# A change to a kernel

A Trainium2 kernel in raw Bass. Each change is traced through the code before it is run; then its result is given, and at the end why.

## The inputs

From the reference program:

~~~python
D_MODEL = 1024
BATCH = 1
SEQ = 1024
DEPTH = 2
GRID_W = 64
CTX_LEN = 256
D_MIX = 2 * D_MODEL
SSD_HEADS = 16
SSD_HEAD_DIM = 64
SSD_WIDTH = SSD_HEADS * SSD_HEAD_DIM
SSD_GROUPS = 4
SSD_HPG = SSD_HEADS // SSD_GROUPS
SSD_STATE = 128
SSD_GN = SSD_GROUPS * SSD_STATE
SSD_XBC = SSD_WIDTH + 2 * SSD_GN
SSD_DT = 2 * SSD_HEADS
SSD_CHUNK = 128
SHORT_CONV = 3
DIFF_HEADS = 4
DIFF_DIM = 64
DIFF_WIDTH = DIFF_HEADS * 2 * DIFF_DIM
DIFF_SCALE = DIFF_DIM ** -0.5
Q_BLOCK = 128
ROPE_BASE = 10000.0
ROPE_FREQS = DIFF_DIM // 4
HY_WIDTH = D_MIX - SSD_WIDTH - DIFF_WIDTH
HY_ORDER = 2
HY_BANDS = 16
HY_EMB = 1 + 2 * HY_BANDS
HY_HIDDEN = 64
HY_DECAY_FAST = 0.3
HY_DECAY_SLOW = 1.5
HY_DECAY_TARGET = 1e-2
HY_MIN_DECAY = math.log(HY_DECAY_TARGET) / HY_DECAY_SLOW
HY_MAX_DECAY = math.log(HY_DECAY_TARGET) / HY_DECAY_FAST
IN_SIZES = (SSD_WIDTH, SSD_XBC, SSD_DT, DIFF_WIDTH, DIFF_WIDTH, DIFF_WIDTH, DIFF_WIDTH, 3 * HY_WIDTH, HY_WIDTH)
N_IN = sum(IN_SIZES)
~~~

The reference program's inputs, by name, type and shape:

~~~text
x: float32 [1, 1024, 1024]
c: float32 [1, 1024]
ctx: float32 [1, 256, 1024]
c_ctx: float32 [1024]
w_ada: float32 [2, 1024, 3072]
b_ada: float32 [2, 3072]
w_in: float32 [2, 1024, 7200]
ssd_conv_w: float32 [2, 3, 2048]
ssd_conv_b: float32 [2, 2048]
ssd_dt_bias: float32 [2, 2, 16]
ssd_a_log: float32 [2, 2, 16]
ssd_d: float32 [2, 16]
ssd_norm_w: float32 [2, 1024]
diff_lambda: float32 [2, 4, 64]
hy_conv_w: float32 [2, 3, 1536]
hy_conv_b: float32 [2, 1536]
hy_w1: float32 [2, 33, 64]
hy_b1: float32 [2, 64]
hy_w2: float32 [2, 64, 64]
hy_b2: float32 [2, 64]
hy_w3: float32 [2, 64, 2048]
hy_b3: float32 [2, 2048]
hy_freq: float32 [2, 64]
hy_bias: float32 [2, 2, 512]
w_out: float32 [2, 2048, 1024]
ln_g: float32 [2, 1024]
ln_b: float32 [2, 1024]
~~~

## The kernel

This version passes the check below. Parts that the changes do not touch are left out, as marked.

~~~python
import math
from contextlib import ExitStack, contextmanager
import numpy as np
import concourse.bass as bass
from concourse import mybir
F32 = mybir.dt.float32
F32R = mybir.dt.float32r
ACT = mybir.ActivationFunctionType
ALU = mybir.AluOpType
AX = mybir.AxisListType
P = 128
D = 1024
# ... lines 13 to 23 left out
ORDER = 2
# ... lines 25 to 113 left out
def stage(nc, *names):
    with ExitStack() as ctx:
        sems = [ctx.enter_context(nc.semaphore(n)) for n in names]
        yield ctx, sems
        nums = sorted(s.num for s in sems)
# ... lines 119 to 124 left out
def sb(nc, ctx, name, shape, dtype=F32):
    return ctx.enter_context(nc.sbuf_tensor(name, list(shape), dtype))
def ps(nc, ctx, name, cols):
    return ctx.enter_context(nc.psum_tensor(name, [P, cols], F32))
# ... lines 129 to 131 left out
def norm_stage(nc, tag, u_hi, u_lo, ident, src_lat, src_ctx, c, c_ctx, w_ada, b_ada, mod_dram):
    NCH = 3 * D // GW
    with stage(nc, tag + "c_in", tag + "wada0", tag + "wada1", tag + "bada", tag + "cond_ready",
               tag + "mod_mm", tag + "mod_ready", tag + "modT_mm", tag + "modT_ready",
               tag + "h_in_ctx", tag + "h_in_lat0", tag + "h_in_lat1", tag + "var_ready", tag + "std_ready", tag + "xn_ready",
               tag + "xT_ready", tag + "hi_ready", tag + "u_ready", tag + "lo_ready", tag + "dve_step", tag + "stored") as (ctx, sems):
        (c_in, wada0, wada1, bada, cond_ready, mod_mm, mod_ready, modT_mm, modT_ready, h_in_ctx, h_in_lat0, h_in_lat1, var_ready,
         std_ready, xn_ready, xT_ready, hi_ready, u_ready, lo_ready, dve_step, stored) = sems
# ... lines 140 to 153 left out
        with nc.Block() as block:
            @block.sync
            def _(sp):
                with nc.allow_non_contiguous_dma(reason="two vectors onto the partitions"):
                    sp.dma_start(cond[:, :, 0], c_ctx.rearrange("(k p) -> p k", p=P)).then_inc(c_in, 16)
                    sp.dma_start(cond[:, :, 1], c[0].rearrange("(k p) -> p k", p=P)).then_inc(c_in, 16)
                sp.dma_start(xn[:, 0:CT], src_ctx.rearrange("(t p) n -> p t n", p=P)).then_inc(h_in_ctx, 16)
                for half, h_in in enumerate((h_in_lat0, h_in_lat1)):
                    t = 4 * half
                    sp.dma_start(xn[:, CT + t:CT + t + 4], src_lat[t * P:(t + 4) * P].rearrange("(t p) n -> p t n", p=P)).then_inc(h_in, 16)
                sp.dma_start(ba[:, :], b_ada.partition_broadcast(2)).then_inc(bada, 16)
                for j in range(NCH):
                    if j >= 2:
                        sp.wait_ge(mod_mm, j - 1)
                    sp.dma_start(wa[:, j % 2], w_ada[:, j * GW:(j + 1) * GW].rearrange("(k p) n -> p k n", p=P)).then_inc(wada[j % 2], 16)
                sp.wait_ge(mod_ready, NCH)
                sp.dma_start(mod_dram, mod[:, 2 * D:3 * D]).then_inc(stored, 16)
                sp.wait_ge(stored, 16)
            @block.scalar
            def _(act):
                act.wait_ge(c_in, 32)
                act.activation(cond[:], cond[:], ACT.Silu).then_inc(cond_ready, 1)
                for t in range(TT):
                    act.wait_ge(var_ready, t + 1)
                    act.activation(mv[:, t, 2:3], mv[:, t, 1:2], ACT.Sqrt).then_inc(std_ready, 1)
                act.wait_ge(modT_ready, 1)
                n = 0
                for b in batches:
                    for k in range(KD):
                        act.wait_ge(xT_ready, n + 1)
                        w = len(b) * P
                        scale = modT[:, KD + k, (b[0] >= CT):(b[0] >= CT) + 1]
                        shift = modT[:, k, (b[0] >= CT):(b[0] >= CT) + 1]
                        x = px[:, (n % 4) * BANK:(n % 4) * BANK + w]
                        act.activation(u_hi[:, k, b[0] * P:b[0] * P + w], x, ACT.Identity, scale=scale, bias=shift).then_inc(hi_ready, 1)
                        if n >= 4:
                            act.wait_ge(lo_ready, n - 3)
                        act.activation(u[:, n % 4, 0:w], x, ACT.Identity, scale=scale, bias=shift).then_inc(u_ready, 1)
                        n += 1
            @block.vector
            def _(dve):
# ... lines 195 to 230 left out
            @block.tensor
            def _(pe):
                pe.wait_ge(cond_ready, 1)
                for j in range(NCH):
                    pe.wait_ge(wada[j % 2], 16 * (j // 2 + 1))
                    if j >= 2:
                        pe.wait_ge(mod_ready, j - 1)
                    for k in range(KD):
                        mm = pe.matmul(pm[0:2, (j % 2) * BANK:(j % 2 + 1) * BANK], cond[:, k], wa[:, j % 2, k], start=(k == 0), stop=(k == KD - 1))
                    mm.then_inc(mod_mm, 1)
                pe.wait_ge(mod_ready, NCH)
                for k in range(2 * KD):
                    mm = pe.transpose(pT[:, 2 * k:2 * k + 2], mod[:, k * P:(k + 1) * P], ident[0:2, 0:2])
                mm.then_inc(modT_mm, 1)
                n = 0
                for b in batches:
                    pe.wait_ge(xn_ready, b[-1] + 1)
                    for k in range(KD):
                        if n >= 4:
                            pe.wait_ge(u_ready, n - 3)
                        for i, t in enumerate(b):
                            mm = pe.transpose(px[:, (n % 4) * BANK + i * P:(n % 4) * BANK + (i + 1) * P], xn[:, t, k * P:(k + 1) * P], ident[:, :])
                        mm.then_inc(xT_ready, 1)
                        n += 1
def filter_work(chunks, pieces):
# ... lines 256 to 267 left out
    for c, (J, o, q, tok) in enumerate(chunks + [(0, 0, 0, 0)]):
# ... lines 269 to 271 left out
        for s in range(max(J, J_prev) // 2):
            if s < J // 2:
                put("PE", "E", c, s, 0.9, ("ACT", "S", 1, pieces - 1), ("DVE", "W", 0, 0), *([("DVE", "E", c, s - 1)] if s else []))
                put("DVE", "E", c, s, 1.5 if s == 0 else 0.8, ("PE", "E", c, s), ("SP", "DEC", c - o, 0))
                put("ACT", "Q", c, s, 0.7, ("DVE", "E", c, s))
                put("POOL", "A", c, s, 1.6, ("ACT", "Q", c, s))
# ... lines 278 to 286 left out
        if J:
            put("PE", "N", c, 0, 0.5, ("POOL", "A", c, J // 2 - 1))
            put("ACT", "RS", c, 0, 3.4, ("PE", "N", c, 0))
            for lvl, cost in enumerate((4.9, 5.4, 3.3, 2.5, 1.7) if J == 8 else (1.6,)):
                put("DVE", "B", c, lvl, cost, *([("SP", "ST", prev, 0)] if c else []))
    return work, needs
POINTS = 4
def weave(tiles, n_rope, chunks, pieces):
    work, needs = filter_work(chunks, pieces)
    slots = {e: [[] for _ in range(len(tiles) + 1)] for e in work}
    slots["PE"] = [[[] for _ in range(POINTS)] for _ in range(len(tiles) + 1)]
# ... lines 298 to 324 left out
    for m, (on_pe, on_dve, on_act) in enumerate(tiles):
        for p in range(POINTS):
# ... lines 327 to 331 left out
            for _ in range(2):
# ... lines 333 to 348 left out
def project_stage(nc, tag, u_hi, u_lo, w_in, runs, convs, swap_d, cos_d, sin_d, tri, feat_d, decay_d, filters, w1_d, b1_d, w2_d, b2_d, w3_d, b3_d, freq_d, bias_d):
    CW = P
    n_taps = sum(bias.shape[0] // P for _, bias in convs)
# ... lines 352 to 368 left out
    with stage(nc, tag + "w0_in", tag + "w1_in", tag + "tables_in", tag + "w_rounded", tag + "w_split", tag + "pad_ready", tag + "acc_ready", tag + "acc_free",
               tag + "swapped", tag + "conv_step", tag + "finished", tag + "silu_done", tag + "ctx_copied", tag + "qk_rounded", tag + "qk_split",
               tag + "stored0", tag + "stored1", tag + "mlp_in", tag + "w3_in", tag + "mat_in", tag + "dec_in", tag + "bias_in", tag + "mlp_mm", tag + "mlp_step", tag + "sin_done",
               tag + "w_step", tag + "e_mm", tag + "e_ready", tag + "fixed", tag + "squared", tag + "sq_added", tag + "norm_mm", tag + "norm_step", tag + "dft_step", tag + "r_ready",
               tag + "k_mm", tag + "k_read", tag + "skip_added", tag + "k_step", tag + "k_stored") as (ctx, sems):
        (w0_in, w1_in, tables_in, w_rounded, w_split, pad_ready, acc_ready, acc_free, swapped, conv_step, finished, silu_done, ctx_copied, qk_rounded, qk_split,
         stored0, stored1, mlp_in, w3_in, mat_in, dec_in, bias_in, mlp_mm, mlp_step, sin_done, w_step, e_mm, e_ready, fixed, squared, sq_added, norm_mm, norm_step, dft_step, r_ready,
         k_mm, k_read, skip_added, k_step, k_stored) = sems
# ... lines 377 to 395 left out
        R = sb(nc, ctx, tag + "R", [P, 8, 2, 2 * CW])
        Tm = sb(nc, ctx, tag + "Tm", [P, 16, 2 * CW])
# ... lines 398 to 404 left out
        spare = R[:].rearrange("p j a n -> p (j a n)")
# ... lines 406 to 412 left out
        with nc.Block() as block:
            @block.sync
            def _(sp):
                def filter_load(kind, a):
# ... lines 417 to 430 left out
                    elif kind == "BI":
                        J, o, q, tok = chunks[a]
                        sp.wait_ge(r_ready, a + 1)
# ... lines 434 to 467 left out
            @block.gpsimd
            def _(pool):
                def filter_sum(c, s):
                    J, o, q, tok = chunks[c]
                    x = turns_before[c] + s
                    if x == 0:
                        pool.wait_ge(stored0, 16 * (n_rope // 2))
                        pool.wait_ge(stored1, 16 * (n_rope // 2))
                    pool.wait_ge(squared, x + 1)
                    if s == 0:
                        if c:
                            pool.wait_ge(norm_mm, c)
                        pool.tensor_tensor(sum_sq, sq[:, 0:2 * CW], sq[:, 2 * CW:4 * CW], ALU.add).then_inc(sq_added, 2)
                    else:
                        for half in range(2):
                            pool.wait_ge(sq_added, 2 * x + half)
                            pool.tensor_tensor(sum_sq, sum_sq, sq[:, half * 2 * CW:(half + 1) * 2 * CW], ALU.add).then_inc(sq_added, 1)
                pool.wait_ge(pad_ready, 1)
                for m in range(NT):
                    for item, c, s in slots["POOL"][m]:
                        filter_sum(c, s)
                    pool.wait_ge(w_in_sem[m % 2], 16 * (m // 2 + 1))
                    if m >= 2:
                        pool.wait_ge(acc_ready, m - 1)
                    pool.tensor_tensor(w_hi[:, m % 2], wt[:, m % 2], zero[:].unsqueeze(2).to_broadcast([P, KD, P]), ALU.add).then_inc(w_rounded, 1)
                    pool.wait_ge(w_rounded, m + 1)
                    pool.tensor_tensor(w_lo[:, m % 2], wt[:, m % 2], w_hi[:, m % 2], ALU.subtract).then_inc(w_split, 1)
                for item, c, s in slots["POOL"][NT]:
                    filter_sum(c, s)
            @block.tensor
            def _(pe):
# ... lines 499 to 534 left out
                def spectra(c, s):
                    J, o, q, tok = chunks[c]
                    x = turns_before[c] + s
                    if s == 0:
                        pe.wait_ge(mat_in, 16 * (1 + (J != chunks[0][0])))
                        pe.wait_ge(norm_step, 2 * c + 1)
                        pe.wait_ge(r_ready, c + 1)
                    else:
                        pe.wait_ge(k_read, x)
                    for kk in range(2):
                        k = 2 * s + kk
                        for e in range(2):
                            out, cols = S1[:, (2 * kk + e) * CW:(2 * kk + e + 1) * CW], slice(e * CW, (e + 1) * CW)
                            if e and k == 0:
                                pe.matmul(out, mats[:, 4 * J], R[:, 0, 0, cols], start=True, stop=False)
                                pe.matmul(out, mats[:, 4 * J + 1], R[:, 0, 0, 0:CW], start=False, stop=False)
                            else:
                                pe.matmul(out, mats[:, 4 * k + 2 * e], R[:, k, 0, cols], start=True, stop=False)
                            mm = pe.matmul(out, mats[:, 4 * k + 2 * e + 1], R[:, k, 1, cols], start=False, stop=True)
# ... lines 554 to 589 left out
            @block.scalar
            def _(act):
# ... lines 592 to 611 left out
                def filter_act(kind, a, b):
                    if kind == "S":
                        sine(a, b)
                    elif kind == "Q":
# ... lines 616 to 658 left out
            @block.vector
            def _(dve):
                do = Steps(dve, dft_step)
                levels = {}
# ... lines 663 to 702 left out
                def transform(c, lvl):
                    J, o, q, tok = chunks[c]
                    if lvl == 0:
# ... lines 706 to 712 left out
                        levels[c] = butterfly_levels(do, J, eo[:], R, Tm)
                    next(levels[c])
                    if lvl == (4 if J == 8 else 0):
                        dve.sem_inc(r_ready, 1)
# ... lines 717 to 785 left out
def v_dt_stage(nc, tag, u_hi, u_lo, w_in, tri, ident, dt_bias, a_log, v_d, las_d, small):
    to_end, whole, grow = (small[:, i] for i in range(3))
    H2 = 2 * HEADS
    with stage(nc, tag + "wv_in", tag + "wdt_in", tag + "wdt_split", tag + "wv_rounded", tag + "wv_split", tag + "vec_in", tag + "v_mm", tag + "v_copied", tag + "v_out", tag + "dt_mm", tag + "dt_copied", tag + "dtT_mm",
               tag + "dve_step", tag + "act_step", tag + "la_mm", tag + "la_ready", tag + "laT_mm", tag + "laT_ready", tag + "ldt_step", tag + "la_out") as (ctx, sems):
        wv_in, wdt_in, wdt_split, wv_rounded, wv_split, vec_in, v_mm, v_copied, v_out, dt_mm, dt_copied, dtT_mm, dve_step, act_step, la_mm, la_ready, laT_mm, laT_ready, ldt_step, la_out = sems
# ... lines 792 to 812 left out
        flat = "p t h -> p (t h)"
        lam = pl[:, 0:N].rearrange("p (t h) -> p t h", h=H2)
        end = pl[:, BANK:BANK + N].rearrange("p (t h) -> p t h", h=H2)
        with nc.Block() as block:
            @block.sync
            def _(sp):
                with nc.allow_non_contiguous_dma(reason="128 columns of w_in"):
                    sp.dma_start(wdt[:], w_in[:, DT0:DT0 + P].rearrange("(k p) n -> p k n", p=P)).then_inc(wdt_in, 16)
                sp.dma_start(bias[:], dt_bias.rearrange("a h -> (a h)").partition_broadcast(P)).then_inc(vec_in, 16)
                sp.dma_start(alog[:], a_log.rearrange("a h -> (a h)").partition_broadcast(P)).then_inc(vec_in, 16)
                sp.dma_start(wv[:], w_in[:, V0:V0 + HYW].rearrange("(k p) n -> p k n", p=P)).then_inc(wv_in, 16)
                sp.wait_ge(laT_ready, 3)
                sp.dma_start(las_d.rearrange("a h t -> h a t"), laS[:].bitcast(F32)).then_inc(la_out, 16)
                sp.wait_ge(la_out, 16)
            @block.tensor
            def _(pe):
# ... lines 829 to 858 left out
            @block.gpsimd
            def _(pool):
                pool.wait_ge(wv_in, 16)
                for k in range(0, KD):
                    pool.tensor_copy(wv_s[0][:, k], wv[:, k]).then_inc(wv_rounded, 1)
                    pool.wait_ge(wv_rounded, k + 1)
                    pool.tensor_tensor(wv_s[1][:, k], wv[:, k], wv_s[0][:, k], ALU.subtract).then_inc(wv_split, 1)
            @block.scalar
            def _(act):
                act.wait_ge(vec_in, 32)
                act.activation(alog[:], alog[:], ACT.Exp).then_inc(act_step, 1)
                act.wait_ge(dve_step, 2)
                act.activation(tmp[:, 1], tmp[:, 1], ACT.Exp, scale=-1.0).then_inc(act_step, 1)
                act.wait_ge(act_step, 2)
                act.activation(tmp[:, 1], tmp[:, 1], ACT.Ln, bias=1.0).then_inc(act_step, 1)
                act.wait_ge(ldt_step, 1)
                act.activation(ldt[:].rearrange(flat), ldt[:].rearrange(flat), ACT.Ln).then_inc(ldt_step, 1)
                for t in range(TT):
                    act.wait_ge(v_mm, t + 1)
                    act.activation(vb[:, t], pv[:, (t % 2) * BANK:(t % 2 + 1) * BANK], ACT.Copy).then_inc(v_copied, 1)
                    act.wait_ge(v_copied, t + 1)
                    act.dma_start(v_d[t * P:(t + 1) * P], vb[:, t]).then_inc(v_out, 16)
                act.wait_ge(dve_step, 8)
                act.activation(to_end.rearrange(flat), to_end.rearrange(flat), ACT.Exp).then_inc(act_step, 1)
                act.activation(whole.rearrange(flat), pl[:, BANK:BANK + N], ACT.Exp).then_inc(act_step, 1)
                act.activation(grow, la, ACT.Exp)
                act.wait_ge(v_out, 16 * TT)
            @block.vector
            def _(dve):
# ... lines 888 to 904 left out
                dve.tensor_tensor(dt.rearrange(flat), tmp[:, 1], tmp[:, 2], ALU.add).then_inc(dve_step, 1)
# ... lines 906 to 909 left out
                dve.tensor_scalar(ldt[:].rearrange(flat), dt.rearrange(flat), 1e-37, None, ALU.max).then_inc(ldt_step, 1)
# ... lines 911 to 923 left out
                dve.tensor_tensor(to_end.rearrange(flat), to_end.rearrange(flat), dt.rearrange(flat), ALU.mult).then_inc(dve_step, 1)
R2 = math.sqrt(0.5)
C1, C3 = math.cos(math.pi / 8), math.cos(3 * math.pi / 8)
class Steps:
    def __init__(self, engine, sem):
        self.engine, self.sem, self.n = engine, sem, 0
    def add(self, out, a, b):
        self.engine.tensor_tensor(out, a, b, ALU.add).then_inc(self.sem, 1)
        self.n += 1
    def sub(self, out, a, b):
        self.engine.tensor_tensor(out, a, b, ALU.subtract).then_inc(self.sem, 1)
        self.n += 1
    def scale(self, out, a, s):
        self.engine.tensor_scalar(out, a, s, None, ALU.mult).then_inc(self.sem, 1)
        self.n += 1
    def axpy(self, out, s, a, b, op=ALU.add):
        self.engine.scalar_tensor_tensor(out, a, s, b, ALU.mult, op).then_inc(self.sem, 1)
# ... lines 941 to 947 stand in the diff
        return R[:, k, 1]
    if J == 2:
        do.add(r(0), u[:, 0], u[:, 1])
        do.sub(w(0), u[:, 0], u[:, 1])
        do.scale(R[:, 1], u[:, 0:2], 1.0)
        do.level()
        yield
        return
# ... lines 956 to 964 stand in the diff
    do.sub(r(4), s[:, 0], s[:, 2])
    do.sub(w(4), s[:, 1], s[:, 3])
    do.add(Tm[:, 14:16], s[:, 0:2], s[:, 2:4])
    do.sub(r(2), d[:, 1], d[:, 3])
    do.add(w(2), d[:, 1], d[:, 3])
    do.axpy(r(1), R2, a2, u[:, 0])
    do.axpy(r(3), -R2, a2, u[:, 0])
    do.axpy(w(1), R2, b2, u[:, 4])
# ... lines 973 to 977 left out
    do.level()
    yield
    do.add(r(0), Tm[:, 14], Tm[:, 15])
    do.sub(w(0), Tm[:, 14], Tm[:, 15])
# ... lines 982 to 987 left out
    do.level()
# ... lines 989 to 991 left out
    do.sub(r(7), r(1), Tm[:, 10])
    do.sub(r(5), r(3), Tm[:, 9])
    do.sub(w(7), Tm[:, 12], w(1))
    do.sub(w(5), Tm[:, 13], w(3))
    do.level()
    yield
    do.add(r(1), r(1), Tm[:, 10])
    do.add(r(3), r(3), Tm[:, 9])
    do.add(w(1), Tm[:, 12], w(1))
    do.add(w(3), Tm[:, 13], w(3))
    do.level()
    yield
# ... lines 1004 to 1010 stand in the diff
        return Q[:, k, 1]
    def t(i):
        return Tm[:, i]
    if J == 2:
        do.add(t(0), q(0), v(0))
        do.sub(t(1), q(0), v(0))
        do.level()
        yield
        do.add(y[:, 0:2], Tm[:, 0:2], Q[:, 1])
        do.level()
        yield
        return
    for at, k in ((0, 1), (4, 3), (10, 2)):
        do.add(Tm[:, at:at + 2], Q[:, k], Q[:, 8 - k])
        do.sub(Tm[:, at + 2:at + 4], Q[:, k], Q[:, 8 - k])
    do.add(t(8), q(0), v(0))
    do.sub(t(9), q(0), v(0))
    do.level()
    yield
    do.add(Q[:, 0], Tm[:, 8:10], Q[:, 4])
    do.sub(Q[:, 1], Tm[:, 8:10], Q[:, 4])
    do.scale(t(14), t(12), R2)
    do.add(q(2), t(0), t(4))
    do.sub(v(2), t(3), t(7))
    do.sub(q(3), t(0), t(4))
# ... lines 1036 to 1040 left out
    do.level()
# ... lines 1042 to 1049 left out
    do.sub(y[:, 4], q(0), t(10))
    do.add(y[:, 2], q(1), t(13))
    do.sub(y[:, 6], q(1), t(13))
    do.add(t(0), q(3), v(3))
    do.sub(t(4), v(3), q(3))
    do.level()
    yield
    do.add(t(1), q(7), t(15))
    do.sub(t(2), t(15), q(7))
    do.add(t(3), v(7), t(5))
    do.sub(t(6), t(5), v(7))
    do.add(y[:, 1], v(0), t(8))
    do.sub(y[:, 5], v(0), t(8))
    do.add(y[:, 3], v(1), t(9))
    do.sub(y[:, 7], v(1), t(9))
    do.add(y[:, 0], y[:, 0], q(2))
    do.add(y[:, 4], y[:, 4], v(2))
    do.axpy(y[:, 2], R2, t(0), y[:, 2])
# ... lines 1068 to 1078 stand in the diff
        pass
TURN_IN = {0: (1,), 1: (2, 3), 2: (4,), 3: (5,), 4: (6,), 5: (7,), 6: (8,), 7: (9,), 8: (10,), 9: (11,), 10: (12,), 11: (13,), 12: (14,), 13: (15,)}
FIRST_STEP = 3
def matrix_block(k, i):
    return i if k == 0 else 4 + 3 * (k - 1) + (0, 1, 1, 2)[i]
def attention_hyena_stage(nc, tag, layer, first_tile, ident, lam_vecs, qk_d, v_d, gate_d, hp_d, kf_d, fwd_d, inv_d, o_d):
    tiles = list(range(first_tile, TT))
    nq = len(tiles)
    t0 = first_tile * P
    units = [(h, q) for h in range(AH) for q in tiles]
    NU = len(units)
    J = LAT // P
    phases = [(c, o) for pair in (0, 2) for o in range(ORDER) for c in (pair, pair + 1)]
    NS = 4 * len(phases)
    rows_in = [(x, c, half) for x, c in ((0, 0), (0, 1), (1, 0), (1, 1), (0, 2), (1, 2), (0, 3), (1, 3)) for half in range(2)]
    NI = max(NU + 4, FIRST_STEP + NS + 2)
    def keys(q):
        return CTX if q < CT else T
# ... lines 1097 to 1102 stand in the diff
    before = [sum(batches[:n]) for n in range(NU + 1)]
    with stage(nc, tag + "lam_in", tag + "s00_in", tag + "s01_in", tag + "s10_in", tag + "s11_in", tag + "v0_in", tag + "v1_in",
               tag + "lam_step", tag + "lam_exp", tag + "scored", tag + "maxed", tag + "exped", tag + "mix_step", tag + "mixed", tag + "turned",
               tag + "turned_copied", tag + "pv_done", tag + "squared", tag + "log_done", tag + "rms_ready", tag + "scaled", tag + "o_turned",
# ... lines 1107 to 1117 stand in the diff
        q_s = sb(nc, ctx, tag + "q", [P, 2, 2, T], F32R)
        k_hi = sb(nc, ctx, tag + "k_hi", [P, 2, 2, T], F32R)
        k_lo = sb(nc, ctx, tag + "k_lo", [P, 2, 2, T], F32R)
        g_s = sb(nc, ctx, tag + "g", [P, 2, T])
        v_s = sb(nc, ctx, tag + "v", [P, 2, TT, P])
        prob = sb(nc, ctx, tag + "prob", [P, 3, T])
        mix = sb(nc, ctx, tag + "mix", [P, 2, T])
        mixT = sb(nc, ctx, tag + "mixT", [P, TT, P])
# ... lines 1126 to 1141 left out
        R = sb(nc, ctx, tag + "R", [P, 2, J, 2, P])
        Tm = sb(nc, ctx, tag + "Tm", [P, 16, P])
# ... lines 1144 to 1152 left out
        def flat(buf, c):
            return buf[:, c].rearrange("p j n -> p (j n)")
        with nc.Block() as block:
            @block.sync
            def _(sp):
# ... lines 1158 to 1175 left out
                def load_spectra(n):
                    p, s = divmod(n, 4)
                    c, o = phases[p]
                    if n >= 2:
                        sp.wait_ge(y_ready, n - 1)
                    sp.dma_start(K[:, n % 2], kf_d[o][:, 4 * s:4 * s + 4, P * c:P * (c + 1)]).then_inc(k_in[n % 2], 16)
                    if s == 0:
                        sp.dma_start(kn[:], kf_d[o][:, 2 * J, P * c:P * (c + 1)]).then_inc(kn_in, 16)
                sp.dma_start(flat(u, 0), chunk_rows(0)).then_inc(u_in[0], 16)
                sp.dma_start(lv[:], lam_vecs.partition_broadcast(P)).then_inc(lam_in, 16)
                load(0)
                sp.dma_start(fwd[:], fwd_d).then_inc(mats_in, 16)
                sp.dma_start(flat(u, 1), chunk_rows(1)).then_inc(u_in[1], 16)
                for n in range(2):
                    load_spectra(n)
                sp.dma_start(inv[:], inv_d).then_inc(mats_in, 16)
                for c in range(2):
                    sp.dma_start(flat(x, c), chunk_rows(4 + c)).then_inc(x_in[c], 16)
                load(1)
                for c in range(2, 4):
                    sp.dma_start(flat(u, c), chunk_rows(c)).then_inc(u_in[c], 16)
                    sp.dma_start(flat(x, c), chunk_rows(4 + c)).then_inc(x_in[c], 16)
                for i in range(NI):
# ... lines 1199 to 1202 left out
                    if back_at >= 0 and back_at % 4 == 0 and back_at // 4 < len(phases):
                        p = back_at // 4
                        c, o = phases[p]
                        if o == 0:
                            sp.wait_ge(z_step, c + 1)
                            sp.dma_start(flat(x, c), chunk_rows(8 + c)).then_inc(x_in[c], 16)
                        else:
                            sp.wait_ge(out_ready, c + 1)
                            sp.dma_start(o_d[1536 + P * c:1536 + P * (c + 1), CTX:T], flat(u, c)).then_inc(hy_stored, 16)
# ... lines 1212 to 1218 left out
                sp.wait_ge(hy_stored, 64)
            @block.tensor
            def _(pe):
# ... lines 1222 to 1236 left out
                def turn(n, b, with_out):
                    h, q = units[n]
                    if b == 0:
                        pe.wait_ge(mixed, n + 1)
                        pe.wait_ge(rows_copied, rows_before(n + 2))
# ... lines 1242 to 1264 left out
                def turn_rows(n):
                    which, c, half = rows_in[n]
                    if half == 0:
                        pe.wait_ge((u_in, x_in)[which][c], 16)
                    if n:
                        pe.wait_ge(rows_copied, n)
                    for j in range(4 * half, 4 * half + 4):
                        mm = pe.transpose(pT[:, (j % 4) * P:(j % 4 + 1) * P], (u, x)[which][:, c, j], ident[:, :])
                    mm.then_inc(rows_turned, 1)
                def forward(n):
                    p, s = divmod(n, 4)
                    f = phases[p][0] % 2
                    if n == 0:
                        pe.wait_ge(mats_in, 32)
                    if s == 0:
                        pe.wait_ge(r_ready, p + 1)
                    if n:
                        pe.wait_ge(q_copied, n)
                    for k in (2 * s, 2 * s + 1):
                        for part in range(2):
                            out = pH[:, (2 * (k % 2) + part) * P:(2 * (k % 2) + part + 1) * P]
                            pe.matmul(out, fwd[:, matrix_block(k, 2 * part)], R[:, f, k, 0], start=True, stop=False)
                            mm = pe.matmul(out, fwd[:, matrix_block(k, 2 * part + 1)], R[:, f, k, 1], start=False, stop=True)
                    mm.then_inc(x_mm, 1)
                def backward(n):
                    p, s = divmod(n, 4)
                    c, o = phases[p]
                    f = c % 2
                    pe.wait_ge(y_ready, n + 1)
                    for k in (2 * s, 2 * s + 1):
                        for part in range(2):
                            out = pH[:, (2 * (k % 2) + part) * P:(2 * (k % 2) + part + 1) * P]
                            for i in range(2):
                                m = inv[:, matrix_block(k, 2 * part + i)]
                                left, right = (m, R[:, f, k, i]) if o == 0 else (R[:, f, k, i], m)
                                mm = pe.matmul(out, left, right, start=(i == 0), stop=(i == 1))
                    mm.then_inc(q_mm, 1)
# ... lines 1302 to 1330 left out
            @block.scalar
            def _(act):
# ... lines 1333 to 1352 left out
                def copy_rows(n):
                    which, c, half = rows_in[n]
                    act.wait_ge(rows_turned, n + 1)
                    act.activation((u, x)[which][:, c, 4 * half:4 * half + 4].rearrange("p j n -> p (j n)"), pT[:, 0:BANK], ACT.Copy).then_inc(rows_copied, 1)
                def copy_back(n):
                    p, s = divmod(n, 4)
                    act.wait_ge(q_mm, n + 1)
                    act.activation(R[:, phases[p][0] % 2, 2 * s:2 * s + 2].rearrange("p k a n -> p (k a n)"), pH[:, 0:BANK], ACT.Copy).then_inc(q_copied, 1)
# ... lines 1361 to 1363 left out
                for i in range(NI + 1):
# ... lines 1365 to 1370 left out
                        norm(i - 3)
                    if turning > 2:
                        copy(i - 2, 1)
                    if i < NU:
                        exp(i, 0)
                    if turning:
                        copy(i - 2, turning - 1)
                    if i < NU:
# ... lines 1379 to 1384 stand in the diff
                levels = {}
                dve.memset(cst[:, 0:1], RMS_EPS)
                dve.memset(cst[:, 1:2], math.log(1.0 - lam_init(layer))).then_inc(lam_step, 1)
                dve.wait_ge(lam_in, 16)
                dve.tensor_tensor(lt[:], lv[:, 0:4:2], lv[:, 1:4:2], ALU.mult).then_inc(lam_step, 1)
                dve.wait_ge(lam_step, 2)
                dve.tensor_reduce(lam[:, 0:2], lt[:], AX.X, ALU.add).then_inc(lam_step, 1)
                dve.wait_ge(lam_exp, 1)
# ... lines 1393 to 1422 left out
                def products(n):
                    p, s = divmod(n, 4)
                    f = phases[p][0] % 2
                    xs = pH[:].rearrange("p (k a n) -> p k a n", k=2, a=2)
                    kr, ki = (K[:, n % 2, i:4:2].unsqueeze(2).to_broadcast([P, 2, 2, P]) for i in range(2))
                    y = R[:, f, 2 * s:2 * s + 2]
                    dve.wait_ge(k_in[n % 2], 16 * (n // 2 + 1))
                    dve.wait_ge(x_mm, n + 1)
                    if n:
                        dve.wait_ge(y_ready, n)
                    if s == 0:
                        dve.wait_ge(kn_in, 16 * (p + 1))
                        dve.tensor_tensor(y[:, 1], xs[:, 1], kr[:, 1], ALU.mult).then_inc(prod_step, 1)
                        dve.tensor_tensor(y[:, 0, 0], xs[:, 0, 0], K[:, n % 2, 0], ALU.mult).then_inc(prod_step, 1)
                        dve.tensor_tensor(y[:, 0, 1], xs[:, 0, 1], kn[:], ALU.mult).then_inc(prod_step, 1)
                    else:
                        dve.tensor_tensor(y, xs, kr, ALU.mult).then_inc(prod_step, 3)
                    dve.tensor_tensor(pt[:], xs, ki, ALU.mult).then_inc(prod_step, 1)
                    dve.wait_ge(prod_step, 5 * n + 4)
                    dve.tensor_tensor(y[:, :, 0], y[:, :, 0], pt[:, :, 1], ALU.subtract).then_inc(prod_step, 1)
                    dve.tensor_tensor(y[:, :, 1], y[:, :, 1], pt[:, :, 0], ALU.add).then_inc(y_ready, 1)
                def backs(p, first, last):
# ... lines 1445 to 1469 stand in the diff
                for i in range(NI):
                    if i < NU:
                        maximum(i, 0)
                    if 3 <= i < NU + 3:
                        scale(i - 3)
                    if 1 <= i < NU + 1:
                        combine(i - 1)
                    if step_of(i) is not None:
# ... lines 1478 to 1483 left out
                    if part < 2 and 0 <= p - 1 < len(phases):
                        backs(p - 1, *((0, 2), (2, 5))[part])
                    if part >= 2 and 0 <= p + 1 < len(phases):
                        forth(p + 1, *((0, 2), (2, 5))[part - 2])
def ssd_stage(nc, tag, first_tile, tri, ident, small, skip, sel_d, xbc_d, las_d, gate_z, o_d):
# ... lines 1489 to 1496 left out
    needed = list(dict.fromkeys(c for _, c, _ in steps))
# ... lines 1498 to 1506 left out
    with stage(nc, tag + "xb0_in", tag + "xb1_in", tag + "o0_in", tag + "o1_in", tag + "o2_in", tag + "seg0_in", tag + "seg1_in", tag + "seg2_in", tag + "seg3_in", tag + "skip_in", tag + "sel_in",
               tag + "zeroed", tag + "built", tag + "picked", tag + "turned", tag + "x_copied", tag + "end_scaled", tag + "state_mm", tag + "state_ready",
               tag + "diffed", tag + "cb_mm", tag + "cb_copied", tag + "exped", tag + "u_mm", tag + "u_scaled", tag + "w_ready", tag + "y_mm", tag + "skipped", tag + "gated",
               tag + "stored0", tag + "stored1") as (ctx, sems):
        (xb0_in, xb1_in, o0_in, o1_in, o2_in, seg0_in, seg1_in, seg2_in, seg3_in, skip_in, sel_in, zeroed, built, picked, turned, x_copied, end_scaled, state_mm, state_ready,
         diffed, cb_mm, cb_copied, exped, u_mm, u_scaled, w_ready, y_mm, skipped, gated, stored0, stored1) = sems
# ... lines 1513 to 1536 left out
        with nc.Block() as block:
            @block.sync
            def _(sp):
# ... lines 1540 to 1585 left out
            @block.tensor
            def _(pe):
# ... lines 1588 to 1600 left out
                def step(g, n):
                    d, c, nxt = steps[n]
                    at = 2 * NSTEP * g + n
                    pe.wait_ge(end_scaled, TT * g + needed.index(c) + 1)
# ... lines 1605 to 1672 left out
            @block.scalar
            def _(act):
# ... lines 1675 to 1710 left out
            @block.gpsimd
            def _(pool):
                def prep(g, p):
                    c = needed[p]
                    if p == 0:
                        pool.wait_ge(picked, g + 1)
                        if g:
                            pool.wait_ge(state_mm, 2 * NSTEP * g)
                    pool.wait_ge(x_copied, TT * g + p + 1)
                    x = tok[:, g % 2, c, 0:XG].rearrange("p (h e) -> p h e", h=HPG).unsqueeze(1).to_broadcast([P, 2, HPG, HD])
                    pool.tensor_tensor(xend[:, c], x, mine[:, g % 2, 0, c].unsqueeze(3).to_broadcast([P, 2, HPG, HD]), ALU.mult).then_inc(end_scaled, 1)
                for tick in range(TICKS):
                    g, j = divmod(tick, NO)
                    for p in preps(j) if g < GROUPS else []:
                        prep(g, p)
            @block.vector
            def _(dve):
# ... lines 1728 to 1798 left out
def hyena_stage(nc, tag, J, tok0, ident, hp_d, kf_d, fwd_d, inv_d, o_d):
    n = J * P
    CTS = HYW // P
    HALF = HYW // 2
    with stage(nc, tag + "v_in", tag + "x1_in", tag + "x2_in", tag + "mats_in", tag + "k0_in", tag + "k1_in", tag + "turned", tag + "tok_ready",
               tag + "dft_step", tag + "r_ready", tag + "x_mm", tag + "x_read", tag + "prod_step", tag + "y_ready", tag + "q_mm", tag + "q_ready",
               tag + "z_step", tag + "out_ready", tag + "stored") as (ctx, sems):
        (v_in, x1_in, x2_in, mats_in, k0_in, k1_in, turned, tok_ready, dft_step, r_ready, x_mm, x_read, prod_step, y_ready, q_mm, q_ready,
         z_step, out_ready, stored) = sems
# ... lines 1808 to 1812 left out
        R = sb(nc, ctx, tag + "R", [P, 2, J, 2, HALF])
        Tm = sb(nc, ctx, tag + "Tm", [P, 2, 16, HALF])
# ... lines 1815 to 1822 left out
        with nc.Block() as block:
            @block.sync
            def _(sp):
                sp.dma_start(xg[:], rows(0)).then_inc(v_in, 16)
                sp.dma_start(x1T, rows(HYW)).then_inc(x1_in, 16)
                sp.dma_start(fwd[:], fwd_d[:, 0:4 * J]).then_inc(mats_in, 16)
                sp.dma_start(K[:], kf_d[0]).then_inc(k_in[0], 16)
                sp.dma_start(inv[:], inv_d).then_inc(mats_in, 16)
                sp.wait_ge(tok_ready, 2 * J)
                sp.dma_start(xg[:], rows(2 * HYW)).then_inc(x2_in, 16)
                sp.wait_ge(y_ready, 2 * J)
                sp.dma_start(K[:], kf_d[1]).then_inc(k_in[1], 16)
                for h in range(2):
                    sp.wait_ge(out_ready, h + 1)
                    sp.dma_start(o_d[1536 + h * HALF:1536 + (h + 1) * HALF, tok0:tok0 + n].rearrange("(c p) t -> p c t", p=P), xg[:, 2 * h:2 * h + 2]).then_inc(stored, 16)
                sp.wait_ge(stored, 32)
            @block.tensor
            def _(pe):
# ... lines 1841 to 1852 left out
                pe.wait_ge(mats_in, 32)
                def forward(i):
                    o, h, k = turns[i]
                    if k == 0:
                        pe.wait_ge(r_ready, 2 * o + h + 1)
# ... lines 1858 to 1860 left out
                    for part in range(2):
                        out = pX[:, (i % 4) * BANK + part * HALF:(i % 4) * BANK + (part + 1) * HALF]
                        pe.matmul(out, fwd[:, 4 * k + 2 * part], R[:, h, k, 0], start=True, stop=False)
                        mm = pe.matmul(out, fwd[:, 4 * k + 2 * part + 1], R[:, h, k, 1], start=False, stop=True)
                    mm.then_inc(x_mm, 1)
                def backward(i):
                    o, h, k = turns[i]
                    pe.wait_ge(y_ready, i + 1)
                    if i >= 4:
                        pe.wait_ge(q_ready, i - 3)
                    for part in range(2):
                        at = (i % 4) * BANK + part * HALF
                        m1, m2 = inv[:, 4 * k + 2 * part], inv[:, 4 * k + 2 * part + 1]
                        if o == 0:
                            pe.matmul(pQ[:, at:at + HALF], m1, R[:, h, k, 0], start=True, stop=False)
                            mm = pe.matmul(pQ[:, at:at + HALF], m2, R[:, h, k, 1], start=False, stop=True)
                        else:
                            for ct in range(CTS // 2):
                                out = pQ[:, at + ct * P:at + (ct + 1) * P]
                                pe.matmul(out, R[:, h, k, 0, ct * P:(ct + 1) * P], m1, start=True, stop=False)
                                mm = pe.matmul(out, R[:, h, k, 1, ct * P:(ct + 1) * P], m2, start=False, stop=True)
                    mm.then_inc(q_mm, 1)
# ... lines 1883 to 1889 left out
            @block.scalar
            def _(act):
                for i in range(2 * J):
                    act.wait_ge(turned, i + 1)
                    dst = u[:, :, i] if i < J else x1[:, :, i - J]
                    act.activation(dst, pX[:, (i % 2) * BANK:(i % 2) * BANK + HYW].rearrange("p (h n) -> p h n", h=2), ACT.Copy).then_inc(tok_ready, 1)
                for i, (o, h, k) in enumerate(turns):
                    act.wait_ge(q_mm, i + 1)
                    act.activation(R[:, h, k].rearrange("p a n -> p (a n)"), pQ[:, (i % 4) * BANK:(i % 4 + 1) * BANK], ACT.Copy).then_inc(q_ready, 1)
            @block.vector
            def _(dve):
                do = Steps(dve, dft_step)
                dve.wait_ge(tok_ready, 2 * J)
                def forth(o, h):
                    butterfly(do, J, u[:, h], R[:, h], Tm[:, h])
                    do.level()
                    dve.sem_inc(r_ready, 1)
                def products(o, h):
                    dve.wait_ge(k_in[o], 16)
                    for k in range(J):
# ... lines 1910 to 1913 left out
                        dve.wait_ge(x_mm, i + 1)
                        if i >= 2:
                            dve.wait_ge(y_ready, i - 1)
                        if k == 0:
                            dve.tensor_tensor(t[:, 0], x[:, 0], kr, ALU.mult).then_inc(prod_step, 1)
                            dve.tensor_tensor(t[:, 1], x[:, 1], kn, ALU.mult).then_inc(prod_step, 1)
                        else:
                            dve.tensor_tensor(t[:, 0:2], x, kr.unsqueeze(1).to_broadcast([P, 2, HALF]), ALU.mult).then_inc(prod_step, 2)
                        dve.tensor_tensor(t[:, 2:4], x, ki.unsqueeze(1).to_broadcast([P, 2, HALF]), ALU.mult).then_inc(x_read, 1)
                        dve.wait_ge(prod_step, 3 * i + 2)
                        dve.wait_ge(x_read, i + 1)
                        dve.tensor_tensor(R[:, h, k, 0], t[:, 0], t[:, 3], ALU.subtract).then_inc(prod_step, 1)
                        dve.tensor_tensor(R[:, h, k, 1], t[:, 1], t[:, 2], ALU.add).then_inc(y_ready, 1)
                def back(o, h):
                    dve.wait_ge(prod_step, 3 * (2 * o + h + 1) * J)
                    dve.wait_ge(y_ready, (2 * o + h + 1) * J)
                    dve.wait_ge(q_ready, (2 * o + h + 1) * J)
                    butterfly_back(do, J, R[:, h], Tm[:, h], u[:, h])
                    if o == 0:
                        dve.tensor_tensor(u[:, h], u[:, h], x1[:, h], ALU.mult).then_inc(z_step, 1)
                        dve.wait_ge(z_step, h + 1)
                    else:
                        dve.wait_ge(x2_in, 16)
                        x4 = xg[:, 2 * h:2 * h + 2].rearrange("p c (j q) -> p j c q", q=P)
                        dve.tensor_tensor(x4, x4, u[:, h].rearrange("p j (c q) -> p j c q", q=P), ALU.mult).then_inc(out_ready, 1)
# ... lines 1939 to 1950 left out
def output_stage(nc, tag, first_tile, tri, o_d, w_out, norm_w, mod_d, ln_g, ln_b, h_lat, h_ctx, dst_lat, dst_ctx):
    tiles = list(range(first_tile, TT))
    NT = len(tiles)
    with stage(nc, tag + "w0_in", tag + "w1_in", tag + "w2_in", tag + "nw_in", tag + "vec_in", tag + "o_in", tag + "h_in", tag + "w_rounded", tag + "w_split", tag + "o_rounded", tag + "o_split", tag + "squared",
               tag + "sq_mm", tag + "out_mm", tag + "ms_ready", tag + "rms_ready", tag + "a_read", tag + "b_read", tag + "h_read", tag + "step",
               tag + "var_ready", tag + "std_ready", tag + "done", tag + "stored0", tag + "stored1") as (ctx, sems):
        (w0_in, w1_in, w2_in, nw_in, vec_in, o_in, h_in, w_rounded, w_split, o_rounded, o_split, squared, sq_mm, out_mm, ms_ready, rms_ready, a_read, b_read, h_read, step,
         var_ready, std_ready, done, stored0, stored1) = sems
# ... lines 1959 to 1977 left out
        with nc.Block() as block:
            @block.sync
            def _(sp):
# ... lines 1981 to 2007 left out
            @block.tensor
            def _(pe):
                for i in range(NT):
                    s = i % 2
                    pe.wait_ge(squared, i + 1)
                    if i:
                        pe.wait_ge(ms_ready, i)
                    for k in range(SSD_TILES):
                        mm = pe.matmul(pR[:, 0:1], sq[:, k], tri[:, 2, 0:1], start=(k == 0), stop=(k == SSD_TILES - 1))
                    mm.then_inc(sq_mm, 1)
                    pe.wait_ge(o_split, i + 1)
                    if i:
                        pe.wait_ge(a_read, i)
                    for acc, first, last in ((pA, 0, SSD_TILES), (pB, SSD_TILES, KM)):
                        if first and i:
                            pe.wait_ge(b_read, i)
                        for k in range(first, last):
                            if i == 0:
                                pe.wait_ge(w_split, k + 1)
                            for n, (op, wp) in enumerate(PASSES):
                                for c in range(0, D, BANK):
                                    mm = pe.matmul(acc[:, c:c + BANK], (o_hi, o_lo)[op][:, s, k], (w_hi, w_lo)[wp][:, k, c:c + BANK],
                                                   start=(k == first and n == 0), stop=(k == last - 1 and n == 2))
                        mm.then_inc(out_mm, 1)
            @block.scalar
            def _(act):
# ... lines 2034 to 2064 left out
            @block.vector
            def _(dve):
                def split(i):
# ... lines 2068 to 2071 left out
                for k in range(KM):
# ... lines 2073 to 2078 left out
                    if k == 1:
                        split(0)
                dve.wait_ge(vec_in, 64)
                n = 0
                for i, t in enumerate(tiles):
# ... lines 2084 to 2093 left out
                    if i + 1 < NT:
                        split(i + 1)
# ... lines 2096 to 2119 left out
def hybrid_backbone(nc, a, out):
# ... lines 2121 to 2133 left out
    with ExitStack() as ctx:
# ... lines 2135 to 2137 left out
        with stage(nc, "const_in") as (_, (const_in,)):
            with nc.Block() as block:
                @block.sync
                def _(sp):
                    sp.dma_start(ident[:], a["c_ident"]).then_inc(const_in, 16)
                    sp.dma_start(tri[:], a["c_tri"]).then_inc(const_in, 16)
                    sp.wait_ge(const_in, 32)
# ... lines 2145 to 2187 left out
~~~

## The check

Each version is built for the chip and then run in the instruction-level simulator with its race detector on. The run must end, and the outputs must be finite and agree with the reference within bounds. A version can fail by a data race, a semaphore race, a deadlock, NaN or inf, wrong values, a read of memory that it has not written, or a refusal by the build. The simulator fills memory that was never written with NaN and refuses most reads of bytes that still belong to an earlier tile.

## Change 1, to the kernel above

~~~diff
--- before.py
+++ after.py
@@ -941,7 +941,11 @@
         self.n += 1
     def level(self):
         self.engine.wait_ge(self.sem, self.n)
-def butterfly_levels(do, J, u, R, Tm):
+def butterfly_differences(do, u, Tm):
+    for j in (1, 2, 3):
+        do.sub(Tm[:, 7 + j], u[:, j], u[:, 8 - j])
+        do.add(Tm[:, 10 + j], u[:, j], u[:, 8 - j])
+def butterfly_levels(do, J, u, R, Tm, split=False):
     def r(k):
         return R[:, k, 0]
     def w(k):
@@ -956,9 +960,8 @@
     s, d = Tm[:, 0:4], Tm[:, 4:8]
     do.add(s, u[:, 0:4], u[:, 4:8])
     do.sub(d, u[:, 0:4], u[:, 4:8])
-    for j in (1, 2, 3):
-        do.sub(Tm[:, 7 + j], u[:, j], u[:, 8 - j])
-        do.add(Tm[:, 10 + j], u[:, j], u[:, 8 - j])
+    if not split:
+        butterfly_differences(do, u, Tm)
     do.level()
     yield
     a1, a2, a3, b1, b2, b3 = (Tm[:, i] for i in range(8, 14))
@@ -1004,7 +1007,13 @@
 def butterfly(do, J, u, R, Tm):
     for level in butterfly_levels(do, J, u, R, Tm):
         pass
-def butterfly_back_levels(do, J, Q, Tm, y):
+def butterfly_last(do, Tm, y):
+    do.add(y[:, 1], y[:, 1], Tm[:, 1])
+    do.add(y[:, 7], y[:, 7], Tm[:, 2])
+    do.add(y[:, 3], y[:, 3], Tm[:, 3])
+    do.add(y[:, 5], y[:, 5], Tm[:, 6])
+    do.level()
+def butterfly_back_levels(do, J, Q, Tm, y, split=False):
     def q(k):
         return Q[:, k, 0]
     def v(k):
@@ -1068,11 +1077,8 @@
     do.axpy(y[:, 6], R2, t(4), y[:, 6])
     do.level()
     yield
-    do.add(y[:, 1], y[:, 1], t(1))
-    do.add(y[:, 7], y[:, 7], t(2))
-    do.add(y[:, 3], y[:, 3], t(3))
-    do.add(y[:, 5], y[:, 5], t(6))
-    do.level()
+    if not split:
+        butterfly_last(do, Tm, y)
     yield
 def butterfly_back(do, J, Q, Tm, y):
     for level in butterfly_back_levels(do, J, Q, Tm, y):
@@ -1097,6 +1103,8 @@
     def step_of(i):
         n = i - FIRST_STEP
         return n if 0 <= n < NS else None
+    def pool_steps(p):
+        return 6 * (p + 1) + 4 * max(p - 1, 0)
     def rows_before(i):
         return 1 + sum(len(TURN_IN.get(t, ())) for t in range(i))
     batches = [-(-keys(q) // BANK) for _, q in units]
@@ -1107,11 +1115,11 @@
                tag + "gated", tag + "stored0", tag + "stored1",
                *(tag + "u%d_in" % c for c in range(4)), *(tag + "x%d_in" % c for c in range(4)), *(tag + "k%d_in" % c for c in range(2)), tag + "kn_in",
                tag + "mats_in", tag + "rows_turned", tag + "rows_copied", tag + "dft_step", tag + "r_ready", tag + "x_mm", tag + "prod_step", tag + "y_ready",
-               tag + "q_mm", tag + "q_copied", tag + "z_step", tag + "out_ready", tag + "hy_stored") as (ctx, sems):
+               tag + "q_mm", tag + "q_copied", tag + "back_done", tag + "pool_step", tag + "z_step", tag + "out_ready", tag + "hy_stored") as (ctx, sems):
         (lam_in, s00_in, s01_in, s10_in, s11_in, v0_in, v1_in, lam_step, lam_exp, scored, maxed, exped, mix_step, mixed, turned, turned_copied,
          pv_done, squared, log_done, rms_ready, scaled, o_turned, gated, stored0, stored1) = sems[:25]
         u_in, x_in, k_in = sems[25:29], sems[29:33], sems[33:35]
-        (kn_in, mats_in, rows_turned, rows_copied, dft_step, r_ready, x_mm, prod_step, y_ready, q_mm, q_copied, z_step, out_ready, hy_stored) = sems[35:]
+        (kn_in, mats_in, rows_turned, rows_copied, dft_step, r_ready, x_mm, prod_step, y_ready, q_mm, q_copied, back_done, pool_step, z_step, out_ready, hy_stored) = sems[35:]
         stored = (stored0, stored1)
         score_in = ((s00_in, s01_in), (s10_in, s11_in))
         value_in = (v0_in, v1_in)
@@ -1379,6 +1387,32 @@
                         exp(i, 1)
                     for r in TURN_IN.get(i, ()):
                         copy_rows(r)
+            @block.gpsimd
+            def _(pool):
+                do = Steps(pool, pool_step)
+                def finish(p):
+                    c, o = phases[p]
+                    pool.wait_ge(back_done, p + 1)
+                    butterfly_last(do, Tm, u[:, c])
+                    if o == 0:
+                        pool.wait_ge(rows_copied, rows_in.index((1, c, 1)) + 1)
+                        pool.tensor_tensor(flat(u, c), flat(u, c), flat(x, c), ALU.mult).then_inc(z_step, 1)
+                        pool.wait_ge(z_step, c + 1)
+                    else:
+                        pool.wait_ge(x_in[c], 32)
+                        pool.tensor_tensor(flat(u, c), flat(u, c), flat(x, c), ALU.mult).then_inc(out_ready, 1)
+                def differences(p):
+                    c, o = phases[p]
+                    if o == 0:
+                        pool.wait_ge(rows_copied, rows_in.index((0, c, 1)) + 1)
+                    if p == 1:
+                        pool.wait_ge(r_ready, 1)
+                    butterfly_differences(do, u[:, c], Tm)
+                for p in range(-2, len(phases)):
+                    if p >= 0:
+                        finish(p)
+                    if p + 2 < len(phases):
+                        differences(p + 2)
             @block.vector
             def _(dve):
                 do = Steps(dve, dft_step)
@@ -1445,25 +1479,26 @@
                     c, o = phases[p]
                     if first == 0:
                         dve.wait_ge(q_copied, 4 * p + 4)
-                        levels[p, 1] = butterfly_back_levels(do, J, R[:, c % 2], Tm, u[:, c])
+                        if p == len(phases) - 1:
+                            dve.wait_ge(out_ready, c)
+                        levels[p, 1] = butterfly_back_levels(do, J, R[:, c % 2], Tm, u[:, c], split=True)
                     for lvl in range(first, last):
                         next(levels[p, 1], None)
                     if last == 5:
-                        if o == 0:
-                            dve.wait_ge(rows_copied, rows_in.index((1, c, 1)) + 1)
-                            dve.tensor_tensor(flat(u, c), flat(u, c), flat(x, c), ALU.mult).then_inc(z_step, 1)
-                        else:
-                            dve.wait_ge(x_in[c], 32)
-                            dve.tensor_tensor(flat(u, c), flat(u, c), flat(x, c), ALU.mult).then_inc(out_ready, 1)
+                        dve.sem_inc(back_done, 1)
                 def forth(p, first, last):
                     c, o = phases[p]
                     if first == 0:
                         if o == 0:
                             dve.wait_ge(rows_copied, rows_in.index((0, c, 1)) + 1)
+                            if c >= 2:
+                                dve.wait_ge(out_ready, c - 1)
                         else:
                             dve.wait_ge(z_step, c + 1)
-                        levels[p, 0] = butterfly_levels(do, J, u[:, c], R[:, c % 2], Tm)
+                        levels[p, 0] = butterfly_levels(do, J, u[:, c], R[:, c % 2], Tm, split=True)
                     for lvl in range(first, last):
+                        if lvl == 1:
+                            dve.wait_ge(pool_step, pool_steps(p))
                         next(levels[p, 0])
                     if last == 5:
                         dve.sem_inc(r_ready, 1)
~~~

### Trace

1. The hunks in order:
 - `butterfly_differences` now holds the six ops that write Tm rows 8..13. `butterfly_levels` gains `split`, which skips them.
 - `butterfly_last` now holds the four adds y1, y7, y3, y5 with Tm rows 1, 2, 3, 6, plus `do.level()`. `butterfly_back_levels` gains `split` too.
 - `pool_steps(p)` is added, together with two semaphores, `back_done` and `pool_step`.
 - A new gpsimd block holds `finish` and `differences`, touching Tm, u, x, `z_step` and `out_ready`.
 - Vector `backs` loses the last adds and the gating multiply, increments `back_done`, and waits on `out_ready` for the last phase. `forth` gains waits on `out_ready` and `pool_step`.

2. Semaphore unpacking. The name list inserts `back_done`, `pool_step` after `q_copied` and before `z_step`; the unpacking after `sems[35:]` has the same order, 16 names on both sides. The first 35 are untouched. The core has 256 semaphores by the Trainium skill's overview; this stage takes 51.

3. Default callers. `split=False` leaves `butterfly` and `butterfly_back` with the same ops in the same order: the differences still precede the first `do.level()`, and the last adds still sit between two yields. `project_stage` and `hyena_stage` are unaffected.

4. Phase order. `phases` = (0,0),(1,0),(0,1),(1,1),(2,0),(3,0),(2,1),(3,1), numbered 0..7. The Vector loop calls `backs(p - 1, ...)` for part < 2 and `forth(p + 1, ...)` for part >= 2. The lines computing p and part are left out, but the guards `0 <= p - 1` and `0 <= p + 1` and the halves fit: forth0, forth1, backs0, forth2, backs1, forth3, ..., forth7, backs6, backs7. The gpsimd loop runs diff0, diff1, fin0, diff2, fin1, diff3, ..., fin5, diff7, fin6, fin7.

5. Do the `pool_step` counts agree? Each diff adds 6 and each fin 4; the multiply uses other semaphores. Totals after diff p: diff0 6, diff1 12, diff2 12+4+6=22, diff3 32, diff4 42, diff7 72. The formula `6 * (p + 1) + 4 * max(p - 1, 0)` gives 6, 12, 22, 32, 42 and, for 7, 48+24=72. Each wait asks for the exact total, so all six writes have finished. Only gpsimd increments it.

6. Does the wait stand before the first reader of Tm 8..13? `a1, a2, ... = (Tm[:, i] for i in range(8, 14))` comes after the first yield. `if lvl == 1: dve.wait_ge(pool_step, ...)` precedes the `next` that runs that part. Level 0 writes Tm 0..7 only, disjoint from what gpsimd is writing. Closed.

7. Can gpsimd overwrite Tm 8..13 while Vector still reads the previous contents?
 - diff0: nothing earlier uses Tm.
 - diff1: `if p == 1: pool.wait_ge(r_ready, 1)`. That increment follows forth0's last `do.level()`, so forth0's reads are finished.
 - diff2: gpsimd has passed `back_done` 1. Vector had by then done forth1 and backs0, each closed by a level. After it only forth2 can run, which stops before level 1.
 - diff5: `back_done` 4 covers forth4 and backs3. Likewise diff7 with `back_done` 6.
 No overlap is found.

8. Can Vector overwrite Tm 1, 2, 3, 6 before `butterfly_last` has read them? After backs0, forth2 (o=1) waits `z_step` 1, incremented by fin0's multiply, which stands behind fin0's `do.level()`. forth3 waits `z_step` 2. forth4 has o=0 and c=2, so it waits `out_ready` c-1=1, which is fin2. forth5 waits `out_ready` 2, fin3. forth6 and forth7 wait `z_step` 3 and 4, fin4 and fin5. backs7 follows backs6 with no forth between; `dve.wait_ge(out_ready, c)` with c=3 is met by the third increment, fin6 of phase (2,1). Every successor is covered.

9. Is `back_done` raised only after the data landed? It is a sequencer increment, and the Trainium skill's PSUM page warns that such an increment alone does not signal completion. Here the fourth part ends in `do.level()`, a wait for all `dft_step` increments, which sit on the Vector ops themselves. The fifth `next` issues nothing when split. Visible yields in the back generator amount to five with one in the left-out rows, and `next(..., None)` tolerates fewer. So y and Tm rows 1, 2, 3, 6 are complete first.

10. The removed block carried waits. `rows_copied` for x (value 6 for c=0) and `x_in[c]` 32 moved into `finish` with the multiply. In `finish`, the adds are levelled before the multiply reads u, and for o=0 `pool.wait_ge(z_step, c + 1)` stands before diff2 reads u[:, 0]. The GPSIMD page warns that consecutive Pool instructions need a wait when one core reads what another wrote; here partitions match and the waits exist anyway. For o=1 the next diff reads another chunk: after fin2, diff4 reads u[:, 2], guarded by `rows_copied` 10.

11. u as written by others. backs(p) writes u[:, c] on Vector; diff(p)'s reads are complete because forth(p) waited on `pool_step`. SP reloads x after `z_step` c+1, after gpsimd's read of x, and stores u after `out_ready` c+1. Both increments ride on the multiply itself. ACT's copies into u and x precede through `rows_copied`.

12. Could a circle of waits form? diff0 needs `rows_copied` 2, as forth0 does. diff1 needs 4 and `r_ready` 1. fin0 needs `back_done` 1 and `rows_copied` 6; fin1 needs 8. diff4 needs 10, diff5 14, with row 13 turned at tick 11 and forth5 coming near tick 21. fin2 needs the x reload issued after `z_step` 1, two phases earlier. forth1 does not need fin0. Each gpsimd item precedes the Vector item that needs it, and none waits on a later one. The last, fin7, needs `back_done` 8 at steps 32 and 33, ticks 35 and 36; NI is at least 37.

13. Legality. The gpsimd ops are `tensor_tensor` add, subtract and mult on SBUF operands u, x, Tm; none touches PSUM, which GPSIMD cannot reach. Vector and gpsimd contention for the shared port costs time only. No buffer is added. The arithmetic and its order per element are the old ones.

14. No fault is found. The riskiest new access is gpsimd's read of Tm 1, 2, 3, 6 in `finish`, against the next Vector level 0 that writes those rows; `z_step`, the `out_ready` waits in `forth`, and `dve.wait_ge(out_ready, c)` for the last phase close it. The remaining risk lies in the left-out schedule lines and level boundaries. The forecast is that the version passes.

Verdict before the run: it passes the check (chance of passing: 90 in 100).

### Result

The version passed the check. It also gave the right result on a Trainium2 chip.

## Why change 1 passed

A near version failed with a data race:

~~~text
RaceCondition: Single-core race (core 0)
WRITE(l0_at_Tm) without proper synchronization with prior op READ(l0_at_Tm) which is Pool instruction #268, but this WRITE is only synchronized with Pool instructions through #267.
Prior Instruction I-11587 :  PL TensorTensor wait:S[l0_at_back_done]>=7 out=[dt.float32@l0_at_hu_set+2176:[[4096, 128], [1, 128]]] in=[dt.float32@l0_at_hu_set+2176:[[4096, 128], [1, 128]], dt.float32@l0_at_Tm_set+128:[[2048, 128], [1, 128]]] op=AluOpType.add  update:S[l0_at_pool_step]++1
[cut]
~~~

From that version to this one:

~~~diff
--- before.py
+++ after.py
@@ -1480,4 +1480,6 @@
                     if first == 0:
                         dve.wait_ge(q_copied, 4 * p + 4)
+                        if p == len(phases) - 1:
+                            dve.wait_ge(out_ready, c)
                         levels[p, 1] = butterfly_back_levels(do, J, R[:, c % 2], Tm, u[:, c], split=True)
                     for lvl in range(first, last):
~~~

The weak place is the last backward transform. `butterfly_last` on Pool reads Tm rows 1, 2, 3 and 6, and the next Vector work overwrites Tm. For every earlier phase a forth stands between one backs and the next, and its `z_step` or `out_ready` wait proves the previous `finish` done. After phase 6 there is no forth 8, so backs 7 directly follows backs 6. Without the added lines it waits only on `q_copied`, and Vector's latest knowledge of Pool is `pool_step` 72, reached by differences(7), which Pool issues before finish(6).

The message fits. `back_done` >= 7 is finish(6); u offset 2176 = 2·1024 + 128 is chunk 2, row 1; Tm offset 128 is row 1. The unprotected write is likely the opening `do.add(Tm[:, at:at + 2], ...)` of backs 7, and #267 likely the last op of differences(7); the message names neither.

`dve.wait_ge(out_ready, c)` with c = 3 asks for the third increment: phases 2, 3, then 6. It rides on the multiply of finish(6), behind that phase's `do.level()`, so all four adds are complete. The rule, from the message and the code: a write on one engine needs a wait covering the other engine's last read.

The trace in hindsight. The forecast was right, for the right cause. Step 8 decided it: it found that backs7 follows backs6 "with no forth between" and matched `out_ready` 3 to finish(6), which is exactly the near version's failure. Recounted: 51 semaphores; `pool_step` totals 6, 12, 22, 32, 42, 72; `rows_copied` 6, 8, 10, 14. Step 7 works through differences 0, 1, 2, 5 and 7 only; the same argument covers 3, 4 and 6. Steps 4, 9 and 12 rested partly on left-out lines, for the order of backs and forth, a hidden yield and the final ticks. The pass supports these inferences, and the chip run gave the right result too.

To carry over. When the tail of a loop's work moves to another engine and shares scratch rows, check the last iterations separately: the wait that orders reuse may sit in an intervening step that no longer exists there.
